# A change to a kernel

A Trainium2 kernel in raw Bass for eight cores. Each change is traced through the code before it is run; then its result is given, and at the end why.

## The inputs

From the reference program:

~~~python
D_MODEL = 1024
BATCH = 8
SEQ = 2048
DEPTH = 4
DEC_BATCH = 128
DEC_SEQ = 4
PAST_LEN = 16384
PAGE_SIZE = 128
EPS = 1e-6
N_A = (DEPTH + 1) // 2
N_B = DEPTH // 2
CHUNK = 128
D_V = 2 * D_MODEL
H_A = 8
HD_A = D_V // H_A
POOL_WINDOWS = (2, 4, 8, 16)
N_POOL_GROUPS = len(POOL_WINDOWS)
GD_B = D_MODEL // N_POOL_GROUPS
POOL_BUF = max(POOL_WINDOWS) - 1
D_FF = 2816
CONV_W = 3
kernel_name = "hybrid_gmlp_pool_convffn_step"
def setup_inputs(seed: int = 0) -> dict:
    key = jax.random.key(seed)
    ks = jax.random.split(key, 20)
    f32 = jnp.float32
    nrm = lambda k, shape, s: jax.random.normal(k, shape, f32) * s
    return {
        "x_prompt": nrm(ks[0], (BATCH, SEQ, D_MODEL), 1.0),
        "x_sample": nrm(ks[1], (DEC_BATCH, DEC_SEQ, D_MODEL), 1.0),
        "state_pool": nrm(ks[2], (N_B, DEC_BATCH, POOL_BUF, D_MODEL), 1.0),
        "state_ffn_conv": nrm(ks[3], (DEPTH, DEC_BATCH, CONV_W - 1, D_FF), 0.5),
        "norm_mix": 1.0 + nrm(ks[4], (DEPTH, D_MODEL), 0.05),
        "norm_ffn": 1.0 + nrm(ks[5], (DEPTH, D_MODEL), 0.05),
        "norm_final": 1.0 + nrm(ks[6], (D_MODEL,), 0.05),
        "w_in_a": nrm(ks[7], (N_A, D_MODEL, 2 * D_V), D_MODEL ** -0.5),
        "g_v_a": 1.0 + nrm(ks[8], (N_A, D_V), 0.05),
        "w_s_a": nrm(ks[9], (N_A, H_A, CHUNK, CHUNK), CHUNK ** -0.5),
        "b_s_a": 1.0 + nrm(ks[10], (N_A, H_A, CHUNK), 0.05),
        "w_out_a": nrm(ks[11], (N_A, D_V, D_MODEL), D_V ** -0.5),
        "w_pool_b": nrm(ks[12], (N_B, N_POOL_GROUPS, GD_B, GD_B), GD_B ** -0.5),
        "scale_b": 1.0 + nrm(ks[13], (N_B, D_MODEL), 0.1),
        "w_gate": nrm(ks[14], (DEPTH, D_MODEL, D_FF), D_MODEL ** -0.5),
        "w_val": nrm(ks[15], (DEPTH, D_MODEL, D_FF), D_MODEL ** -0.5),
        "conv_w": nrm(ks[16], (DEPTH, CONV_W, D_FF), CONV_W ** -0.5),
        "conv_b": nrm(ks[17], (DEPTH, D_FF), 0.01),
        "w_down": nrm(ks[18], (DEPTH, D_FF, D_MODEL), D_FF ** -0.5),
    }
~~~

## The kernel

This version passes the check below. Parts that the changes do not touch are left out, as marked.

~~~python
import numpy as np
from contextlib import ExitStack
import concourse.bass as bass
import concourse.mybir as mybir
from concourse.bass_utils import run_bass_kernel_spmd
F32 = mybir.dt.float32
BF16 = mybir.dt.bfloat16
I32 = mybir.dt.int32
AF = mybir.ActivationFunctionType
ALU = mybir.AluOpType
N_CORES = 8
D = 1024
# ... lines 13 to 15 left out
SEQ = 2048
NSEQ = 16
NG = 2
NP = 1024
NS = 32
NT = NP + NS
TB = [0, 384, 768, 1056]
TW = [384, 384, 288]
KC = 8
FC = 22
# ... lines 26 to 35 left out
def cols(tt):
    return slice(TB[tt], TB[tt + 1])
# ... lines 38 to 45 left out
class Plan:
# ... lines 47 to 49 left out
        self.num = {}
        self.ready = {}
# ... lines 52 to 65 left out
    def up(self, sig, key=None, by=1):
        self.value[sig] = self.value.get(sig, 0) + by
        self.num[sig, key] = self.value[sig]
        return sig, self.value[sig]
    def job(self, name, cost=0.0, **f):
        j = Job(name, f)
        self.jobs.append(j)
        self.clock += cost
        return j
    def at(self, t, fn):
        self.later.append((t, self.nlater, fn))
        self.nlater += 1
        self.later.sort(key=lambda x: (x[0], x[1]))
    def after(self, d, fn):
        self.at(self.clock + d, fn)
# ... lines 81 to 107 left out
        self.stream.append(dict(key=key, name=name, idx=idx, c0=c0, cw=cw, nk=nk, nb=nk * cw * 2))
# ... lines 109 to 120 left out
            u["sem"] = f"d_ring{self.pos % NRS}"
# ... lines 122 to 139 left out
def make_plan():
    p = Plan()
    up, after, at = p.up, p.after, p.at
    stg_free = [None, None, None]
    for g in range(NG):
        for l in range(DEPTH):
            j = l // 2
            if l % 2 == 0:
                for u in range(4):
                    p.unit(("U", g, l, u), "w_in_a", j, u * 512, 512, KC)
                for u in range(4):
                    p.unit(("V", g, l, u), "w_in_a", j, DV + u * 512, 512, KC)
                for q in range(4):
                    p.unit(("O", g, l, q), "w_out_a", j, q * 256, 256, EC)
            else:
                p.unit(("P", g, l), "w_pool_b", j, 0, 256, KC)
            for u in range(6):
                cw = min(512, DFF - u * 512)
                p.unit(("G", g, l, u), "w_gate", l, u * 512, cw, KC)
                p.unit(("A", g, l, u), "w_val", l, u * 512, cw, KC)
            for dc in range(KC):
                p.unit(("D", g, l, dc), "w_down", l, dc * 128, 128, FC)
    def load_x(g, c):
        buf, k = ("xq", c - 3) if g == 0 and 3 <= c < 6 else ("xs", c % 3)
        p.job("load_x", g=g, c=c, buf=buf, k=k)
        up(f"d_{buf}{k}", (g, c), 16)
    def x_in(g, c, alone=False):
        j = p.job("x_in", 1.15, g=g, c=c, alone=alone)
        up("xt", (g, c))
        p.give(j, p.oldest_pair())
        if alone:
            up("xsq", (g, c))
            return j
        up("xTb", (g, c))
# ... lines 174 to 179 stand in the diff
        p.given_back(j.banks, p.ready["xT", j["g"], j["c"]])
    def y_turn(g, c, sid):
        k = c % 3
        free = stg_free[k] if g + 1 < NG else None
        j = p.job("y_turn", 1.0, g=g, c=c, sid=sid, free=free, k0=0)
        up("yt", (g, c))
        p.give(j, p.oldest_pair())
        y_leave(g, c, j)
# ... lines 188 to 196 left out
    def y_last(sid, stats):
# ... lines 198 to 204 left out
        for j in lo:
            p.held.difference_update(j.banks)
            hi = p.job("y_turn", 0.1, g=NG - 1, c=j["c"], sid=sid, free=None, k0=KC - 1)
            hi.banks = j.banks
            up("yt", (NG - 1, j["c"]))
            y_leave(NG - 1, j["c"], hi)
        y_turn(NG - 1, 8, sid)
    def tok_stats(sid, tt, toks, groups, own):
        j = p.job("tok_stats", 0.15 * len(toks), sid=sid, tt=tt, toks=toks, groups=groups, own=own)
        up("tok", (sid, tt))
# ... lines 215 to 217 left out
            up("yrs", (sid, tt))
            return
        p.given_back(j.banks, up("tokin", (sid, tt)))
        up("nws", (sid, tt))
    def norm_steps(sid, to, tt, gidx, dcs, done, of_x=False):
# ... lines 223 to 229 stand in the diff
            up("ssq", (sid, tt))
            box.append(b)
        def s2():
            p.job("rstd", sid=sid, tt=tt, bank=box[0])
            p.held.remove(box[0])
            p.given_back(box, up("ln", (sid, tt)))
            up("rstd", (sid, tt))
        def s3(i):
            p.job("hn", sid=sid, to=to, tt=tt, gidx=gidx, k0=2 * i, of_x=sid[1] if of_x else None)
            up("hn", (to, 2 * i, tt))
            p.ready[to, tt] = up("hn", (to, 2 * i + 1, tt))
# ... lines 241 to 243 left out
    def x_norm(g, to, tt):
        return ("x", g), to, tt, 0, range(KC)
    def x_done(to, tt):
        return lambda: p.tags.add(("h", to, tt))
    def std_norm(sid, to, tt, gidx, d0, dcs, done, of_x=False):
        s1, s2, s3 = norm_steps(sid, to, tt, gidx, dcs, done, of_x)
        after(d0, s1)
        after(d0 + 1.5, s2)
        for i in range(3):
            after(d0 + 3.8 + 1.6 * i, lambda i=i: s3(i))
        after(d0 + 8.6, lambda: s3(3))
    def residual(sid, dc, tt, sq, pl=None):
        up("res", (sid, dc, tt))
        if sq and 2 <= dc < 7:
            up("fold", (sid, dc - 1, tt))
        if sq:
            up("sq", (sid, dc, tt))
        if sq == "last":
            up("yg", (sid, dc, tt))
        if sq == "pool":
            up("xg", (sid, dc, tt))
    def pool_tile(g, l, sid, tt, done):
# ... lines 266 to 269 left out
        def stats():
            toks = [(i, c * 128, span(c)[1]) for i, c in enumerate(chunks)]
            if tt == 2:
                toks.append((3, NP - 15, 47))
            tok_stats(sid, tt, toks, [(128, 0, 3)] if tt < 2 else [(128, 0, 2), (NS, 2, 3), (47, 3, 4)], False)
            if tt == 2:
                p.job("h47", sid=sid, l=l)
                up("h47", sid)
# ... lines 278 to 282 left out
        def hist():
# ... lines 284 to 286 left out
            if tt == 1:
                jb = p.job("hist", 0.4, sid=sid)
                up("hist", sid)
                p.give(jb, [p.oldest()])
                p.given_back(jb.banks, up("pmB", sid))
            if tt == 2:
                after(6.0, rows)
        def rows():
            jb = p.job("rows", 1.7, g=g, j=j, sid=sid, free=stg_free[1])
            up("rows", sid)
# ... lines 297 to 299 left out
        def o(q):
            for ec in (2 * q, 2 * q + 1):
                jb = p.job("po", 0.3, g=g, j=j, l=l, sid=sid, psid=psid, ec=ec, tt=tt)
                up("po", (sid, ec, tt))
                p.give(jb, [p.oldest()])
                p.given_back(jb.banks, up("res", (psid, ec, tt)))
                up("sq", (psid, ec, tt))
            if q == 3 and tt == 2:
                p.release(("P", g, l), ("po", p.num["po", (sid, 7, 2)]))
# ... lines 309 to 311 left out
            if q == 3:
                std_norm(psid, sid + 1, tt, 4 + l, 2.0, range(KC), done)
        after(2.5, stats)
        for i, (c, h) in enumerate([(c, h) for h in range(2) for c in chunks]):
            after(8.0 + 1.0 * i, lambda c=c, h=h: z(c, h))
        after(13.1, hist)
        for q in range(4):
            after(16.0 + 1.8 * q, lambda q=q: o(q))
    def tile_done(g, l, sid, tt, nxt):
        done = lambda: p.tags.add(("h", sid + 1, tt))
        if nxt == "final":
            cs = range(3 * tt, 3 * tt + 3)
            stats = lambda: tok_stats(sid, tt, [(i, c * 128, span(c)[1]) for i, c in enumerate(cs)], [(128, 0, 3)] if tt < 2 else [(128, 0, 2), (NS, 2, 3)], True)
            if g + 1 == NG and tt == 2:
                after(0.0, lambda: y_last(sid, stats))
# ... lines 327 to 339 stand in the diff
                for i in range(4):
                    after(21.5 + 1.4 * i, lambda i=i: s3(i))
            else:
                for c in cs:
                    after(1.3 + 2.0 * (c % 3), lambda c=c: y_turn(g, c, sid))
# ... lines 345 to 351 left out
    def conv_load(g, l):
        p.job("conv_load", g=g, l=l, n=ncv[0])
# ... lines 354 to 361 left out
    def conv_out(g, l, sid):
        free = [(f"d_cout{ci}", p.value.get(f"d_cout{ci}", 0)) for ci in range(3)]
        j = p.job("conv_out", 0.7, g=g, l=l, sid=sid, free=free)
# ... lines 365 to 375 left out
    def pvd_turn():
        j = p.job("pvd_turn", 0.0)
# ... lines 378 to 390 left out
    def one(name, sig, by=1):
# ... lines 392 to 412 left out
    def gmlp(g, l, sid):
# ... lines 414 to 490 left out
        def stat_samp():
            jb = p.job("stat_samp", 0.3, sid=sid)
            up("samp", sid)
# ... lines 494 to 503 left out
        after(2.4, stat_samp)
        after(5.0, lambda: s_part(7))
        after(14.0, s_last)
        after(9.5, v_out)
        after(3.0, lambda: conv_load(g, l))
        after(20.0, conv_turn)
        for half in range(2):
            for tt in range(3):
                for dc in range(4 * half, 4 * half + 4):
# ... lines 513 to 515 left out
                    jb = p.job("o", TW[tt] / 150.0, u=u, sid=sid, dc=dc, tt=tt)
# ... lines 517 to 519 left out
                    p.given_back(jb.banks, ("res", p.num["res", (sid, dc, tt)]))
# ... lines 521 to 525 left out
    def ffn(g, l, sid, nxt):
        if l % 2:
            steps = [(fc, tt) for us in ((0, 1), (2,), (3,), (4,), (5,)) for tt in range(3) for u in us for fc in range(4 * u, min(4 * u + 4, FC))]
        else:
            steps = [(fc, tt) for tts in ((0, 1), (2,)) for u in (0, 1) for tt in tts for fc in range(4 * u, 4 * u + 4)]
            steps += [(fc, tt) for u in range(2, 6) for tt in range(3) for fc in range(4 * u, min(4 * u + 4, FC))]
        vbank = {}
        if nxt == "final":
            def ahead():
# ... lines 535 to 542 stand in the diff
            p.require(("h", sid, tt))
            ug, ua = p.ensure(("G", g, l, fc // 4)), p.ensure(("A", g, l, fc // 4))
            gb = p.oldest()
            p.held.add(gb)
            ab = p.oldest()
            p.held.add(ab)
            vbank[i] = ab
            jb = p.job("gate", (TW[tt] + (2 if tt else 0)) / 300.0, u=ug, g=g, l=l, sid=sid, i=i, fc=fc, tt=tt)
# ... lines 551 to 553 left out
            jv = p.job("val", TW[tt] / 300.0, u=ua, sid=sid, i=i, fc=fc, tt=tt)
            s = up("val", (sid, i))
            p.give(jv, [ab])
            if tt == 2 and (fc % 4 == 3 or fc == FC - 1):
# ... lines 558 to 563 left out
        def prod(i):
# ... lines 565 to 568 left out
            p.num["mTt", (sid, tt)] = p.num["mT", (sid, i)]
# ... lines 570 to 578 left out
        after(4.0, lambda: conv_out(g, l, sid))
        if g == NG - 1:
            after(12.0, lambda: prompt_out(l, sid))
        if nxt == "pool":
            after(6.0, lambda: conv_load(g, l + 1))
            after(30.0, conv_turn)
        if nxt == "final":
            p.job("warm", sid=sid)
            up("warm", sid)
        sq = {"final": "fin" if g + 1 < NG else "last", "std": "std", "pool": "pool"}[nxt]
# ... lines 589 to 591 left out
        for dc, tt in order:
# ... lines 593 to 664 left out
    sid = 0
# ... lines 666 to 674 left out
def build_program():
# ... lines 676 to 680 left out
    x_prompt = din("x_prompt", [SEQ, D])
    x_sample = din("x_sample", [NSEQ * 4, D])
# ... lines 683 to 711 left out
    num, ready = plan.num, plan.ready
    def at(sig, key=None):
        return sig, num[sig, key]
    es = ExitStack()
    with es:
# ... lines 717 to 721 left out
        def alloc(name, shape, dt, off=None):
            nb = int(np.prod(shape[1:])) * (4 if dt in (F32, I32) else 2)
            if off is None:
                off = cursor[0]
                cursor[0] = al(off + nb)
            assert off + nb <= base + ARENA_BYTES, (name, off + nb - base, ARENA_BYTES)
            return nc.alloc_sbuf_tensor_at(name, list(shape), dt, offset=off), off, al(off + nb)
        xT, _, _ = alloc("xT", [128, KC, NT], F32)
        ring, _, _ = alloc("ring", [128, RING // 2], BF16)
        ident, _, _ = alloc("ident", [128, 128], F32)
        maskT, _, _ = alloc("maskT", [128, 128], F32)
        onesb, _, _ = alloc("onesb", [128, 128], BF16)
        epsb, _, _ = alloc("epsb", [128, 1], F32)
        pvd, _, _ = alloc("pvd", [128, KC, 12], F32)
        pvf, _, _ = alloc("pvf", [128, FC, 16], F32)
        msmf, _, _ = alloc("msmf", [128, 8, 32], F32)
        msmp, _, _ = alloc("msmp", [128, 8, 32], BF16)
        brow, _, _ = alloc("brow", [128, 2, 8, 32], BF16)
        browM, _, _ = alloc("browM", [128, 2, 512], BF16)
        band, _, _ = alloc("band", [128, 4, BANDW], BF16)
        zl, _, _ = alloc("zl", [128, 2, D], BF16)
        convhist, _, _ = alloc("convhist", [128, DEPTH, FC, 2], F32)
        rstd, _, _ = alloc("rstd", [128, NT], F32)
        stg, _, _ = alloc("stg", [128, 2, D], F32)
        vstat, _, _ = alloc("vstat", [128, 4, 4], F32)
        nwt, _, _ = alloc("nwt", [128, 2], F32)
        ASb, o_ASb, _ = alloc("ASb", [128, FC, 8, 6], F32)
        ysx, _, _ = alloc("ysx", [128, D], F32, o_ASb)
        cin, _, _ = alloc("cin", [128, 3, 128], F32)
        cout, _, _ = alloc("cout", [128, 3, 128], F32)
        junk, _, _ = alloc("junk", [128, 1024], BF16)
        nws, _, _ = alloc("nws", [128, 3, 4], F32)
        hB, _, e_hB = alloc("hB", [128, KC, NT], BF16, cursor[0])
        UB, _, e_UB = alloc("UB", [128, EC, NT], BF16, e_hB)
        gvb, _, e_gvb = alloc("gvb", [128, DV], F32, e_UB)
        wsf, _, e_wsf = alloc("wsf", [128, 8, 128], F32, e_gvb)
        wsp, _, e_wsp = alloc("wsp", [128, 2, 8 * 128], BF16, e_wsf)
        vsb, _, e_vsb = alloc("vsb", [128, DV], F32, e_wsp)
        vb, _, e_vb = alloc("vb", [128, 2, DV], BF16, e_vsb)
        sel, _, e_sel = alloc("sel", [128, 4, 32], F32, e_vb)
        gvs, _, _ = alloc("gvs", [128, 512], F32, e_sel)
        mT, _, e_mT = alloc("mT", [128, FC, NT], BF16, e_hB)
        cb, _, e_cb = alloc("cb", [128, 4, 384], F32, e_mT)
        cst, _, _ = alloc("cst", [128, FC * 16], F32, e_mT)
        sqb, _, e_sqb = alloc("sqb", [128, 2, KC, 384], BF16, e_cb)
        h47, _, e_h47 = alloc("h47", [128, KC, 47], F32, e_sqb)
# ... lines 768 to 773 stand in the diff
        def sq_of(tt, kc, own):
            if own:
                return hB[:, kc, cols(tt)]
            if tt == 2 and kc < 2:
                return sqx[:, kc, :]
# ... lines 779 to 784 stand in the diff
                return xs[0:n, c % 3, :]
            return ysx[0:n, :] if c % 3 == 2 else stg[0:n, c % 3, :]
        psum = es.enter_context(nc.psum_tensor("psum", [128, 4096], F32))
        def bank(b, c0=0, c1=512):
            return psum[:, b * 512 + c0: b * 512 + c1]
        def pair(b, n=1024):
            return psum[:, b * 512:b * 512 + n]
        sem = {s: es.enter_context(nc.semaphore("s_" + s)) for s in plan.value}
# ... lines 793 to 798 left out
            def wait_ge(self, sig, value):
                if self.seen.get(sig, 0) < value:
                    self.h.wait_ge(sem[sig], value)
                    self.seen[sig] = value
# ... lines 803 to 807 left out
        def tensor_program():
# ... lines 809 to 813 left out
            def x_in(j):
                g, c = j["g"], j["c"]
                n = span(c)[1]
                name, k = xs_slot(g, c)
                pe.wait_ge(*at(f"d_{name}{k}", (g, c)))
                pe.wait_ge(*at("d_ident"))
                bank_free(j)
                pv = pair(j.banks[0]).rearrange("p (k c) -> p k c", c=128)
                for kc in range(KC):
                    i = tr(pv[:, kc, 0:n], xbuf[name][0:n, k, kc * 128:(kc + 1) * 128], ident[0:n, 0:n])
                i.then_inc(sem["xt"], 1)
            def y_turn(j):
                g, c = j["g"], j["c"]
                col0, n = span(c)
                if g + 1 < NG:
                    pe.wait_ge(*at("res", (j["sid"], 7, c // 3)))
                else:
                    pe.wait_ge(*at("yg", (j["sid"], 7, c // 3)))
                bank_free(j)
                pv = pair(j.banks[0])
                for kc in range(j["k0"], KC):
                    i = tr(pv[0:n, kc * 128:(kc + 1) * 128], xT[:, kc, col0:col0 + n], ident[:])
                i.then_inc(sem["yt"], 1)
            def y_lo(j):
                c = j["c"]
                col0, n = span(c)
                pe.wait_ge(*at("yg", (j["sid"], KC - 2, c // 3)))
# ... lines 841 to 844 left out
            def tok_stats(j):
# ... lines 846 to 848 left out
                pe.wait_ge(*at("sq", (sid, 7, tt)))
# ... lines 850 to 854 left out
                ins.then_inc(sem["tok"], 1)
            def ssq(j):
# ... lines 857 to 860 left out
                pe.wait_ge(*j["src"])
# ... lines 862 to 865 left out
            def pvd_turn(j):
# ... lines 867 to 888 left out
            def conv_out(j):
# ... lines 890 to 894 left out
            def prompt_out(j):
                pe.wait_ge("mT", num["mTt", (j["sid"], 2)])
# ... lines 897 to 907 left out
            def u(j):
                tt, ec = j["tt"], j["ec"]
                w = wview(j["u"])
                pe.wait_ge(*ready[j["sid"], tt])
# ... lines 912 to 917 left out
            def v(j):
                c, h = j["c"], j["h"]
                col0, n = span(c)
                pe.wait_ge(*ready[j["sid"], c // 3])
# ... lines 922 to 929 left out
            def v_samp(j):
                pe.wait_ge(*ready[j["sid"], 2])
# ... lines 932 to 937 left out
            def stat_samp(j):
# ... lines 939 to 943 left out
                i.then_inc(sem["samp"], 1)
# ... lines 945 to 979 left out
            def gate(j):
# ... lines 981 to 984 left out
                pe.wait_ge(*ready[j["sid"], tt])
# ... lines 986 to 999 left out
            def d_lo(j):
                dc, tt = j["dc"], j["tt"]
                w = wview(j["u"])
                pe.wait_ge("mT", num["mTt", (j["sid"], tt)])
# ... lines 1004 to 1007 left out
            def d(j):
                dc, tt = j["dc"], j["tt"]
                w = wview(j["u"])
                pe.wait_ge("mT", num["mTt", (j["sid"], tt)])
# ... lines 1012 to 1020 left out
            def z(j):
# ... lines 1022 to 1028 left out
                for q in range(2):
                    for cc in range(2):
                        kc = 4 * h + 2 * q + cc
                        i = mm(bank(j.banks[0], q * 256, (q + 1) * 256)[0:n, :], lhsT=hB[:, kc, col0:col0 + n], rhs=w[:, kc, :], start=(cc == 0), stop=(cc == 1))
                i.then_inc(sem["z"], 1)
            def hist(j):
# ... lines 1035 to 1040 left out
                i.then_inc(sem["hist"], 1)
            def rows(j):
                pe.wait_ge(*at("h47", j["sid"]))
                bank_free(j)
                b = j.banks[0]
                for kc in range(KC):
                    i = tr(psum[0:47, b * 512 + kc * 128:b * 512 + (kc + 1) * 128], h47[:, kc, :], ident[:])
                i.then_inc(sem["rows"], 1)
            def po(j):
                g, jj, ec, tt, sid = j["g"], j["j"], j["ec"], j["tt"], j["sid"]
                wpv = wview(plan.units["P", g, j["l"]])
                gi, c0 = ec // 2, 3 * tt
                mms = []
                if tt > 0:
                    mms.append((0, 16, z_rows(c0 - 1, ec), band[:, gi, 128:144]))
                elif g > 0:
                    pe.wait_ge(*at("zl", jj))
                    mms.append((0, 16, zl[:, jj, ec * 128:(ec + 1) * 128], band[:, gi, 128:144]))
                for c in range(c0, min(c0 + 3, 8)):
                    wd = 144 if (c < c0 + 2 and c < 7) else 128
                    b0 = 144 if (g == 0 and c == 0) else 0
                    mms.append(((c - c0) * 128, wd, z_rows(c, ec), band[:, gi, b0:b0 + wd]))
                    if b0:
                        mms.append((0, 16, z_rows(c, ec), band[:, gi, 288:304]))
                if tt == 2:
                    pe.wait_ge(*at("pmB", sid))
                    mms.append((256, NS, z_rows(8, ec), band[0:NS, gi, 336:336 + NS]))
                    for cc in range(2):
                        mms.append((256, NS, wpv[:, 2 * gi + cc, (ec % 2) * 128:(ec % 2 + 1) * 128], pmB[:, 2 * gi + cc, :]))
                pe.wait_ge(*at("d_band"))
                pe.wait_ge(*at("zc", (sid, c0 + 2, ec // 4)))
# ... lines 1072 to 1074 left out
                i.then_inc(sem["po"], 1)
            work = dict(x_in=x_in, y_turn=y_turn, y_lo=y_lo, tok_stats=tok_stats, ssq=ssq, pvd_turn=pvd_turn, pvf_turn=pvf_turn, conv_turn=conv_turn,
                        conv_out=conv_out, prompt_out=prompt_out, ws_turn=ws_turn, u=u, v=v, v_samp=v_samp, stat_samp=stat_samp, s=s, o=o, gate=gate, val=val,
                        d_lo=d_lo, d=d, z=z, hist=hist, rows=rows, po=po)
            for j in plan.jobs:
                if j.name in work:
                    work[j.name](j)
        def scalar_program():
# ... lines 1083 to 1087 left out
            def ident_load(j):
                nc.scalar.dma_start(out=ident[:], in_=c_ident).then_inc(sem["d_ident"], 16)
            def x_in(j):
                g, c = j["g"], j["c"]
                col0, n = span(c)
                a.wait_ge(*at("xt", (g, c)))
                pv = pair(j.banks[0]).rearrange("p (k c) -> p k c", c=128)
                if j["alone"]:
                    act(out=hB[:, :, col0:col0 + n], in_=pv[:, :, 0:n], func=AF.Square).then_inc(sem["xsq"], 1)
                    return
# ... lines 1098 to 1103 stand in the diff
                pv = pair(j.banks[0]).rearrange("p (k c) -> p k c", c=128)
                act(out=xT[:, :, col0:col0 + n], in_=pv[:, :, 0:n], func=AF.Copy).then_inc(sem["xTa"], 1)
            def warm(j):
                a.wait_ge(*at("ones", 1))
                act(out=nwt[:, 0:1], in_=epsb[:, 0:1], func=AF.Ln).then_inc(sem["warm"], 1)
            def tok_stats(j):
# ... lines 1110 to 1115 left out
                a.wait_ge(*at("tok", (sid, tt)))
# ... lines 1117 to 1123 left out
            def y_turn(j):
                g, c = j["g"], j["c"]
                n = span(c)[1]
                if g + 1 < NG:
                    return
                if c >= 3:
                    a.wait_ge(*at(f"d_y{c % 3}", (g, c - 3)))
                a.wait_ge(*at("yt", (g, c)))
                a.wait_ge(*at("yrs", (j["sid"], c // 3)))
                act(out=y_slot(g, c)[:, 512:D], in_=bank(j.banks[1])[0:n, :], func=AF.Copy, scale=nws[0:n, 2, c % 3:c % 3 + 1]).then_inc(sem["youtb"], 1)
            def rstd_(j):
# ... lines 1135 to 1137 left out
                act(out=rstd[:, cols(tt)], in_=bank(j["bank"], 0, TW[tt]), func=AF.Ln, bias=epsb[:, 0:1], scale=1.0 / D).then_inc(sem["ln"], 1)
                a.wait_ge(*at("ln", (sid, tt)))
                act(out=rstd[:, cols(tt)], in_=rstd[:, cols(tt)], func=AF.Exp, scale=-0.5).then_inc(sem["rstd"], 1)
            def square(sid, dc, tt, out):
                a.wait_ge(*at("res", (sid, dc, tt)))
                act(out=out, in_=xT[:, dc, cols(tt)], func=AF.Square).then_inc(sem["sq"], 1)
            def o(j):
                square(j["sid"], j["dc"], j["tt"], hB[:, j["dc"], cols(j["tt"])])
            def d(j):
                sid, dc, tt, sq = j["sid"], j["dc"], j["tt"], j["sq"]
                if sq in ("std", "fin", "last"):
                    square(sid, dc, tt, hB[:, dc, cols(tt)])
                    if sq == "last":
                        act(out=xT[:, dc, cols(tt)], in_=xT[:, dc, cols(tt)], func=AF.Copy, scale=pvd[:, dc, 8:9]).then_inc(sem["yg"], 1)
                elif sq == "pool":
                    if tt == 2 and dc >= 2:
                        a.wait_ge(*at("tok", (sid, 0)))
                    square(sid, dc, tt, sq_of(tt, dc, False))
                    a.wait_ge(*at("pvd"))
                    act(out=hB[:, dc, cols(tt)], in_=xT[:, dc, cols(tt)], func=AF.Copy, scale=pvd[:, dc, j["l"] + 1:j["l"] + 2]).then_inc(sem["xg"], 1)
            def po(j):
                square(j["psid"], j["ec"], j["tt"], hB[:, j["ec"], cols(j["tt"])])
            def z(j):
                sid, tt, c, h = j["sid"], j["tt"], j["c"], j["h"]
                col0, n = span(c)
                if c == 8:
                    out = mT[0:NS, 18 + 2 * h:20 + 2 * h, 768:1024]
                    inn = bank(j.banks[0])[0:NS, :].rearrange("p (a b) -> p a b", b=256)
# ... lines 1166 to 1171 left out
            def hist(j):
                a.wait_ge(*at("hist", j["sid"]))
                act(out=pmB[:, :, :], in_=bank(j.banks[0], 0, KC * NS).rearrange("p (k c) -> p k c", c=NS), func=AF.Copy).then_inc(sem["pmB"], 1)
            def rows(j):
# ... lines 1176 to 1178 left out
                a.wait_ge(*at("rows", sid))
# ... lines 1180 to 1183 left out
            def conv_turn(j):
# ... lines 1185 to 1187 left out
                act(out=ASb[:, :, :, 0:2], in_=bank(j.banks[0], 0, FC * 16).rearrange("p (f s r) -> p f s r", s=8, r=2), func=AF.Copy).then_inc(sem["as0"], 1)
            def conv_out(j):
# ... lines 1190 to 1194 left out
            def prompt_out(j):
                a.wait_ge(*j["free"])
                a.wait_ge(*at("pro", j["sid"]))
                act(out=cout[0:2 * FC, 0, :], in_=bank(j.banks[0], 0, 128)[0:2 * FC, :], func=AF.Copy).then_inc(sem["proc"], 1)
            def bias_rows(j):
# ... lines 1200 to 1203 left out
                        act(out=browM[32 * n:32 * n + 1, jj, :].rearrange("o (h r i) -> o h r i", r=2, i=128),
                            in_=stg[32 * n:32 * n + 1, 0, jj * 256:(jj + 1) * 256].rearrange("o (h i) -> o h i", i=128).unsqueeze(2).broadcast_to([1, 2, 2, 128]), func=AF.Copy)
                    for n in range(4):
                        i = act(out=brow[32 * n:32 * n + 1, jj, :, :].rearrange("o h (s i) -> o h s i", i=4),
                                in_=stg[32 * n:32 * n + 1, 0, 512 + 32 * jj:544 + 32 * jj].rearrange("o (h i) -> o h i", i=4).unsqueeze(2).broadcast_to([1, 8, 8, 4]), func=AF.Copy)
# ... lines 1209 to 1214 stand in the diff
                sid, c, h = j["sid"], j["c"], j["h"]
                n = span(c)[1]
                hs = slice(h * 1024, (h + 1) * 1024)
                if c > 0:
                    a.wait_ge(*at("vb", (sid, c - 1, h)))
# ... lines 1220 to 1224 left out
                act(out=junk[0:n, :], in_=vsb[0:n, hs], func=AF.Square, scale=DV ** -0.5, accum_out=vstat[0:n, c % 2, h:h + 1]).then_inc(sem["vsq"], 1)
# ... lines 1226 to 1232 left out
            def v_samp(j):
# ... lines 1234 to 1240 left out
                act(out=junk[:, 0:512], in_=vsb[:, 0:512], func=AF.Square, scale=DV ** -0.5, accum_out=vstat[:, 0, 0:1]).then_inc(sem["vsq"], 1)
            def conv(j):
                sid, i, fc, tt, l, g, b = j["sid"], j["i"], j["fc"], j["tt"], j["l"], j["g"], j["bank"]
                nt, cu = TW[tt], i % 4
                npr = nt if tt < 2 else NP - TB[2]
                if ("fold", (sid - 1, 5, 2)) in num:
# ... lines 1247 to 1258 left out
            def prod(j):
                sid, i, tt = j["sid"], j["i"], j["tt"]
                nt, cu = TW[tt], i % 4
                a.wait_ge(*at("conv", (sid, i)))
                act(out=cb[:, cu, 0:nt], in_=cb[:, cu, 0:nt], func=AF.Silu).then_inc(sem["silu"], 1)
            def cst_(j):
                sid = j["sid"]
                a.wait_ge(*at("cb", (sid, 65)))
# ... lines 1267 to 1273 stand in the diff
                if j.name == "z":
                    last_z[0] = num["zc", (j["sid"], j["c"], j["h"])]
                if j.name in work:
                    work[j.name](j)
        def vector_program():
# ... lines 1279 to 1311 left out
            def x_in(j):
                if j["alone"]:
                    return
                g, c = j["g"], j["c"]
                col0, n = span(c)
                v.wait_ge(*at("xt", (g, c)))
                pv = pair(j.banks[0]).rearrange("p (k c) -> p k c", c=128)
# ... lines 1319 to 1324 stand in the diff
                v.wait_ge(*at("yt", (g, c)))
                v.wait_ge(*at("yrs", (j["sid"], c // 3)))
                if j["free"]:
                    v.wait_ge(*j["free"])
                if g + 1 < NG and c % 3 == 2:
                    v.wait_ge(*at("cst", j["sid"]))
                if g + 1 == NG:
                    if c >= 3:
                        v.wait_ge(*at(f"d_y{c % 3}", (g, c - 3)))
                    ts_(out=y_slot(g, c)[:, 0:512], in0=bank(j.banks[0])[0:n, :], scalar1=nws[0:n, 2, c % 3:c % 3 + 1], scalar2=None, op0=ALU.mult).then_inc(sem["yout"], 1)
                    return
                v.wait_ge(*at("d_gfin", g))
                stt(out=y_slot(g, c), in0=pair(j.banks[0])[0:n, :], scalar=nws[0:n, 2, c % 3:c % 3 + 1], in1=gfin[0:n, :], op0=ALU.mult, op1=ALU.mult).then_inc(sem["yout"], 1)
            def tok_stats(j):
# ... lines 1339 to 1344 left out
                v.wait_ge(*at("tok", (sid, tt)))
# ... lines 1346 to 1350 left out
            def hn(j):
                tt, to = j["tt"], j["to"]
                v.wait_ge(*at("pvd"))
                if j["of_x"] is not None:
                    for c in range(3 * tt, 3 * tt + 3):
                        v.wait_ge(*ready["xT", j["of_x"], c])
                v.wait_ge(*at("rstd", (j["sid"], tt)))
                for kc in (j["k0"], j["k0"] + 1):
                    stt(out=hB[:, kc, cols(tt)], in0=xT[:, kc, cols(tt)], scalar=pvd[:, kc, j["gidx"]:j["gidx"] + 1], in1=rstd[:, cols(tt)],
                        op0=ALU.mult, op1=ALU.mult).then_inc(sem["hn"], 1)
            def add(sid, dc, tt, b):
                tt_(out=xT[:, dc, cols(tt)], in0=bank(b, 0, TW[tt]), in1=xT[:, dc, cols(tt)], op=ALU.add).then_inc(sem["res"], 1)
            def fold(sid, dc, tt, where):
                acc = fold_acc(tt)
                mine = sq_of(tt, dc, where)
                v.wait_ge(*at("sq", (sid, dc, tt)))
# ... lines 1367 to 1378 left out
            def d(j):
                sid, dc, tt, sq = j["sid"], j["dc"], j["tt"], j["sq"]
# ... lines 1381 to 1384 left out
            def h47_(j):
                T0 = NP - 15
                v.wait_ge(*at("res", (j["sid"], 7, 2)))
                tt_(out=h47[:, :, :], in0=xT[:, :, T0:NT], in1=pvd[:, :, j["l"]:j["l"] + 1].broadcast_to([128, KC, 47]), op=ALU.mult).then_inc(sem["h47"], 1)
            def po(j):
                ec, tt, jj = j["ec"], j["tt"], j["j"]
                v.wait_ge(*at("po", (j["sid"], ec, tt)))
                stt(out=xT[:, ec, cols(tt)], in0=bank(j.banks[0], 0, TW[tt]), scalar=pvd[:, ec, 9 + jj:10 + jj], in1=xT[:, ec, cols(tt)],
                    op0=ALU.mult, op1=ALU.add).then_inc(sem["res"], 1)
            def pvd_turn(j):
# ... lines 1395 to 1440 left out
            def stat_samp(j):
                sid = j["sid"]
                v.wait_ge(*at("samp", sid))
# ... lines 1444 to 1454 left out
            def s(j):
# ... lines 1456 to 1461 left out
                else:
                    s_in = psum[:, DV:2 * DV].rearrange("p (u x) -> p u x", x=512)[:, :, 0:4 * NS].rearrange("p u (q t) -> p u q t", t=NS)
                    uv = UB[:, :, col0:col0 + n].rearrange("p (u q) t -> p u q t", q=4)
                tt_(out=uv, in0=s_in, in1=uv, op=ALU.mult).then_inc(sem["su"], 1)
            def conv(j):
                sid, i, fc, tt, l, b = j["sid"], j["i"], j["fc"], j["tt"], j["l"], j["bank"]
                nt, cu = TW[tt], i % 4
                npr = nt if tt < 2 else NP - TB[2]
# ... lines 1470 to 1481 left out
                stt(out=cv, in0=ASb[:, fc, :, 0:4], scalar=w[0], in1=cv, op0=ALU.mult, op1=ALU.add)
                cp(out=convhist[:, l, fc, :], in_=bank(b, npr, npr + 2)).then_inc(sem["conv"], 1)
            def prod(j):
                sid, i, fc, tt = j["sid"], j["i"], j["fc"], j["tt"]
                nt, cu = TW[tt], i % 4
# ... lines 1487 to 1493 stand in the diff
                if j.name in work:
                    work[j.name](j)
        def gpsimd_program():
            q = Engine(nc.gpsimd)
            dma = nc.gpsimd.dma_start
# ... lines 1499 to 1501 left out
            def wload(j):
# ... lines 1503 to 1505 left out
                elif u["key"] == ("U", 0, 0, 1):
                    q.wait_ge(*at("rstd", (("x", 0), 0)))
# ... lines 1508 to 1511 left out
                src = weights[u["name"]][u["idx"]].rearrange("(k p) f -> p k f", p=128)[:, :, u["c0"]:u["c0"] + u["cw"]]
                dma(out=wview(u), in_=src).then_inc(sem[u["sem"]], 16)
            def hist_load(j):
                sq0 = j["g"] * 8
                q.wait_ge(*at("d", (j["sid"], 7, 0)))
                dma(out=mT[0:120, 18:22, 0:256], in_=state_pool[j["j"], sq0 * 15:(sq0 + 8) * 15, :].rearrange("r (a b) -> r a b", b=256)).then_inc(sem["d_hist"], 16)
# ... lines 1518 to 1520 left out
            def band_load(j):
                dma(out=band[:], in_=c_band.rearrange("p (a b) -> p a b", b=BANDW)).then_inc(sem["d_band"], 16)
            work = dict(start=start, wload=wload, hist_load=hist_load, setup_pool=setup_pool, band_load=band_load)
            for j in plan.jobs:
                if j.name in work:
                    work[j.name](j)
        def sync_program():
            sp = Engine(nc.sync)
            dma = nc.sync.dma_start
            def x_rows(g, c):
                return x_prompt[g * NP + c * 128:g * NP + (c + 1) * 128, :] if c < 8 else x_sample[g * NS:(g + 1) * NS, :]
            def load_x(j):
                g, c, k = j["g"], j["c"], j["k"]
                if g == 0 and c >= 6:
                    sp.wait_ge(*plan.units["U", 0, 0, 0]["landed"])
                    sp.wait_ge(*at("xt", (0, c - 6)))
                elif g > 0 and c < 3:
                    sp.wait_ge(*at("tok", (4, 2)))
# ... lines 1539 to 1544 stand in the diff
            def y_turn(j):
                g, c = j["g"], j["c"]
                n = span(c)[1]
                dst = y_prompt[g * NP + c * 128:g * NP + c * 128 + 128, :] if c < 8 else y_sample[g * NS:(g + 1) * NS, :]
                sp.wait_ge(*at("yout", (g, c)))
                if g + 1 < NG:
                    dma(out=dst, in_=y_slot(g, c)).then_inc(sem[f"d_ys{c % 3}"], 16)
                else:
                    sp.wait_ge(*at("youtb", (g, c)))
                    dma(out=dst, in_=y_slot(g, c)).then_inc(sem[f"d_y{c % 3}"], 16)
            def rows(j):
                jj, sq0 = j["j"], j["g"] * 8
                sp.wait_ge(*at("rowc", j["sid"]))
                dma(out=pool_sample[jj].rearrange("(s r) d -> s r d", r=15)[sq0:sq0 + 8, 11:15, :], in_=stg[15:47, 1, :]).then_inc(sem["d_rows"], 16)
                if j["g"] == NG - 1:
                    dma(out=pool_prompt[jj, :, :], in_=stg[0:15, 1, :]).then_inc(sem["d_rows"], 16)
            def conv_load(j):
                r0, n = j["g"] * 16, j["n"]
                if n > 0:
                    sp.wait_ge(*at("cvt", n - 1))
                else:
                    sp.wait_ge(*at("pvf_t"))
                for ci, f0, nf in BLOCKS:
                    dma(out=cin[0:nf * 16, ci, :], in_=state_ffn[j["l"], r0:r0 + 16, f0 * 128:(f0 + nf) * 128].rearrange("r (f c) -> f r c", c=128)).then_inc(sem[f"d_cin{ci}"], 16)
            def conv_out(j):
                r0 = j["g"] * 16
                sp.wait_ge(*at("cout", j["sid"]))
                for ci, f0, nf in BLOCKS:
                    dma(out=conv_sample[j["l"], r0:r0 + 16, f0 * 128:(f0 + nf) * 128].rearrange("r (f c) -> f r c", c=128), in_=cout[0:nf * 16, ci, :]).then_inc(sem[f"d_cout{ci}"], 16)
            def prompt_out(j):
                sp.wait_ge(*at("proc", j["sid"]))
                dma(out=conv_prompt[j["l"], :, :].rearrange("r (f c) -> f r c", c=128), in_=cout[0:2 * FC, 0, :]).then_inc(sem["d_cout0"], 16)
            def pvf_load(j):
                for ci, f0, nf in BLOCKS:
                    dma(out=cin[0:12 * nf, ci, :], in_=conv_w[:, f0 * 128:(f0 + nf) * 128].rearrange("r (f c) -> r f c", c=128)).then_inc(sem[f"d_cin{ci}"], 16)
                    dma(out=cin[12 * nf:16 * nf, ci, :], in_=conv_b[:, f0 * 128:(f0 + nf) * 128].rearrange("r (f c) -> r f c", c=128)).then_inc(sem[f"d_cvb{ci}"], 16)
            def carry(j):
                sp.wait_ge(*at("v", (0, 2, 1)))
                for jj in range(2):
                    dma(out=pool_sample[jj].rearrange("(s r) d -> s r d", r=15)[:, 0:11, :],
                        in_=state_pool[jj].rearrange("(s r) d -> s r d", r=15)[:, 4:15, :]).then_inc(sem["d_carry"], 16)
            def bias_load(j):
                for n in range(4):
                    dma(out=stg[32 * n:32 * n + 1, 0, 0:512].rearrange("o (j x) -> o j x", x=256), in_=b_s_a[:, n * 256:(n + 1) * 256].unsqueeze(0)).then_inc(sem[f"d_bias{n}"], 16)
                for n in range(4):
                    dma(out=stg[32 * n:32 * n + 1, 0, 512:576].rearrange("o (j h i) -> o j h i", h=8, i=4),
                        in_=b_s_a.rearrange("j (h i) -> j h i", i=128)[:, :, 0:4].unsqueeze(0)).then_inc(sem[f"d_bias{4 + n}"], 16)
            def mask_load(j):
                dma(out=maskT[:], in_=c_maskT).then_inc(sem["d_mask"], 16)
            def gvb_load(j):
                sid = j["sid"]
                if sid == 6 or sid == 0:
                    sp.wait_ge(*at("xt", (0, 5)))
                if sid > 0:
                    sp.wait_ge(*at("d", (sid - 1, 7, 2)))
                dma(out=gvb[:], in_=g_v_a[j["j"]].partition_broadcast(128)).then_inc(sem["d_gvb"], 16)
            def gvs_load(j):
                sp.wait_ge(*at("v", (j["sid"], 1, 1)))
                for u in range(4):
                    dma(out=gvs[32 * u:32 * u + 32, :], in_=g_v_a[j["j"], u * 512:(u + 1) * 512].partition_broadcast(32)).then_inc(sem["d_gvs"], 16)
            def ws_load(j):
                sp.wait_ge(*j["free"])
                dma(out=stg[:, 1, :].rearrange("p (h j) -> p h j", j=128), in_=w_s_a[j["j"]].rearrange("h i j -> i h j")).then_inc(sem["d_ws"], 16)
            def msm_load(j):
                sid = j["sid"]
                sp.wait_ge(*at("msm0"))
                if ("msmp", sid - 3) in num:
                    sp.wait_ge(*at("msmp", sid - 3))
                sp.wait_ge(*at("wsf", (sid, 1)))
                for s in range(8):
                    dma(out=msmf[4 * s:4 * s + 4, :, 4 * s:4 * s + 4], in_=wsf[0:4, :, 0:4]).then_inc(sem["d_msm"], 16)
            def v_out(j):
                sr0 = j["g"] * NS
                sp.wait_ge(*at("vout", j["sid"]))
                for u in range(4):
                    dma(out=gmlp_v[j["j"], sr0:sr0 + NS, u * 512:(u + 1) * 512], in_=stg[32 * u:32 * u + 32, 0, 0:512]).then_inc(sem["d_vout"], 16)
            def gfin_load(j):
# ... lines 1622 to 1628 stand in the diff
                if j.name in work:
                    work[j.name](j)
            for s, total in plan.value.items():
                if s.startswith("d_"):
                    sp.wait_ge(s, total)
# ... lines 1634 to 1661 left out
def make_in_maps(inputs, n_cores=N_CORES):
# ... lines 1663 to 1675 left out
    xp = f(inputs["x_prompt"]); xs = f(inputs["x_sample"])
    sp = f(inputs["state_pool"]); sf = f(inputs["state_ffn_conv"])
# ... lines 1678 to 1701 left out
~~~

## The check

Each version is built for the chip and then run in the instruction-level simulator with its race detector on. The run must end, and the outputs must be finite and agree with the reference within bounds. A version can fail by a data race, a semaphore race, a deadlock, NaN or inf, wrong values, a read of memory that it has not written, or a refusal by the build. The simulator fills memory that was never written with NaN and refuses most reads of bytes that still belong to an earlier tile.

## Change 1, to the kernel above

~~~diff
--- before.py
+++ after.py
@@ -174,6 +174,18 @@
         up("xsqa", (g, c))
         p.ready["xT", g, c] = up("xT", (g, c))
         p.given_back(j.banks, p.ready["xT", g, c], up("xsq", (g, c)))
+    def load_xb(tt):
+        p.job("load_xb", tt=tt)
+        up("d_xb", tt, (768, 768, 576)[tt])
+    def x_blk(to, tt):
+        p.job("x_blk", tt=tt)
+        for kc in range(KC):
+            s = up("xblk", (tt, kc))
+        for c in range(3 * tt, 3 * tt + 3):
+            p.ready["xT", 1, c] = s
+        for kc in range(KC):
+            up("xbsq", (tt, kc))
+        p.num["xsq", (1, 3 * tt + 2)] = p.num["xbsq", (tt, KC - 1)]
     def x_copy(j):
         p.job("x_copy", g=j["g"], c=j["c"]).banks = j.banks
         p.ready["xT", j["g"], j["c"]] = up("xTa", (j["g"], j["c"]))
@@ -223,7 +235,7 @@
         box = []
         def s1():
             j = p.job("ssq", 0.16 * len(dcs), sid=sid, tt=tt, dcs=dcs,
-                      src=("xsq", p.num["xsq", (sid[1], 3 * tt + 2)]) if of_x else ("sq", p.num["sq", (sid, 7, tt)]))
+                      src=("xsq" if sid[1] == 0 else "xbsq", p.num["xsq", (sid[1], 3 * tt + 2)]) if of_x else ("sq", p.num["sq", (sid, 7, tt)]))
             b = p.oldest()
             p.held.add(b)
             p.give(j, [b])
@@ -327,13 +339,15 @@
                 return
             after(2.4 if g + 1 < NG else 1.2, stats)
             if g + 1 < NG:
-                def change(c):
-                    y_turn(g, c, sid)
-                    x_in(g + 1, c)
-                    if c < 6:
-                        load_x(g + 1, c + 3)
+                if tt == 0:
+                    load_xb(1)
+                def swap():
+                    x_blk(sid + 1, tt)
+                    if tt == 0:
+                        load_xb(2)
                 for c in cs:
-                    after((3.4 if tt < 2 else 5.0) + 4.6 * (c % 3), lambda c=c: change(c))
+                    after((3.4 if tt < 2 else 5.0) + 2.8 * (c % 3), lambda c=c: y_turn(g, c, sid))
+                after(11.0, swap)
                 s1, s2, s3 = norm_steps(*x_norm(g + 1, sid + 1, tt), x_done(sid + 1, tt), True)
                 after(18.0, s1)
                 after(19.5, s2)
@@ -535,8 +549,7 @@
                 if g + 1 < NG:
                     p.job("gfin_load", g=g, sid=sid)
                     up("d_gfin", g, 16)
-                    for c in range(3):
-                        load_x(g + 1, c)
+                    load_xb(0)
             after(30.0, ahead)
         def gate(i):
             fc, tt = steps[i]
@@ -768,6 +781,8 @@
         pmB, _, e_pmB = alloc("pmB", [128, KC, NS], BF16, e_h47)
         sqx, _, _ = alloc("sqx", [128, 2, 288], BF16, e_pmB)
         xs, _, e_xs = alloc("xs", [128, 3, D], F32, e_cb)
+        xl, _, _ = alloc("xl", [128, KC, 384], F32, e_cb)
+        mTf, _, _ = alloc("mTf", [128, FC, NT // 2], F32, e_hB)
         xq, _, _ = alloc("xq", [128, 3, D], F32, e_UB)
         gfin, _, _ = alloc("gfin", [128, D], F32, e_xs)
         xbuf = {"xs": xs, "xq": xq}
@@ -779,6 +794,10 @@
             return sqb[:, tt % 2, kc, 0:TW[tt]]
         def fold_acc(tt):
             return cb[:, 1 + tt, 0:TW[tt]]
+        def x_land(tt, kc):
+            if tt == 1:
+                return mTf[:, 6 + 2 * kc:8 + 2 * kc, 0:192]
+            return xl[:, kc, 0:TW[tt]]
         def y_slot(g, c):
             n = span(c)[1]
             if g + 1 == NG:
@@ -1098,6 +1117,11 @@
                 act(out=hB[:, 0:4, col0:col0 + n], in_=pv[:, 0:4, 0:n], func=AF.Square).then_inc(sem["xsqa"], 1)
                 a.wait_ge(*at("xTb", (g, c)))
                 act(out=hB[:, 4:8, col0:col0 + n], in_=pv[:, 4:8, 0:n], func=AF.Square).then_inc(sem["xsq"], 1)
+            def x_blk(j):
+                tt = j["tt"]
+                for kc in range(KC):
+                    a.wait_ge(*at("xblk", (tt, kc)))
+                    act(out=hB[:, kc, cols(tt)], in_=xT[:, kc, cols(tt)], func=AF.Square).then_inc(sem["xbsq"], 1)
             def x_copy(j):
                 g, c = j["g"], j["c"]
                 col0, n = span(c)
@@ -1209,6 +1233,8 @@
                 i.then_inc(sem["brow"], 1)
             def u(j):
                 tt, ec = j["tt"], j["ec"]
+                if j["sid"] == 6 and tt == 0 and ec >= 6:
+                    a.wait_ge(*at("xblk", (1, KC - 1)))
                 a.wait_ge(*at("u", (j["sid"], ec, tt)))
                 act(out=UB[:, ec, cols(tt)], in_=bank(j.banks[0], 0, TW[tt]), func=AF.Gelu_apprx_tanh).then_inc(sem["gelu"], 1)
             def v(j):
@@ -1267,7 +1293,7 @@
                 a.wait_ge(*at("mT", (sid, 64)))
                 act(out=cst[:, :].rearrange("p (f s r) -> p f s r", s=8, r=2), in_=ASb[:, :, :, 4:6], func=AF.Copy).then_inc(sem["cst"], 1)
             last_z = [0]
-            work = dict(warm=warm, ident_load=ident_load, x_in=x_in, x_copy=x_copy, tok_stats=tok_stats, y_turn=y_turn, rstd=rstd_, o=o, d=d, po=po, z=z, hist=hist, rows=rows,
+            work = dict(warm=warm, ident_load=ident_load, x_in=x_in, x_blk=x_blk, x_copy=x_copy, tok_stats=tok_stats, y_turn=y_turn, rstd=rstd_, o=o, d=d, po=po, z=z, hist=hist, rows=rows,
                         zl=zl_copy, conv_turn=conv_turn, conv_out=conv_out, prompt_out=prompt_out, bias_rows=bias_rows, u=u, v=v, wsp=wsp_, v_samp=v_samp,
                         conv=conv, prod=prod, cst=cst_)
             for j in plan.jobs:
@@ -1319,6 +1345,15 @@
                 cp(out=xT[:, 4:8, col0:col0 + n], in_=pv[:, 4:8, 0:n]).then_inc(sem["xTb"], 1)
                 v.wait_ge(*at("xsqa", (g, c)))
                 cp(out=xT[:, 0:4, col0:col0 + n], in_=pv[:, 0:4, 0:n]).then_inc(sem["xT"], 1)
+            def x_blk(j):
+                tt = j["tt"]
+                v.wait_ge(*at("d_xb", tt))
+                v.wait_ge(*at("yt", (0, 3 * tt + 2)))
+                for kc in range(KC):
+                    out = xT[:, kc, cols(tt)]
+                    if tt == 1:
+                        out = out.rearrange("p (h x) -> p h x", x=192)
+                    nc.vector.transpose(out=out, in_=x_land(tt, kc)).then_inc(sem["xblk"], 1)
             def y_turn(j):
                 g, c = j["g"], j["c"]
                 n = span(c)[1]
@@ -1487,7 +1522,7 @@
                 v.wait_ge(*at("val", (sid, i)))
                 v.wait_ge(*at("silu", (sid, i)))
                 tt_(out=mT[:, fc, cols(tt)], in0=cb[:, cu, 0:nt], in1=bank(j["bank"], 0, nt), op=ALU.mult).then_inc(sem["mT"], 1)
-            work = dict(x_in=x_in, y_turn=y_turn, tok_stats=tok_stats, hn=hn, o=o, d=d, h47=h47_, po=po, pvd_turn=pvd_turn,
+            work = dict(x_in=x_in, x_blk=x_blk, y_turn=y_turn, tok_stats=tok_stats, hn=hn, o=o, d=d, h47=h47_, po=po, pvd_turn=pvd_turn,
                         pvf_turn=pvf_turn, ws_turn=ws_turn, sel=sel_, spread=spread, vb=vb_, vstat=vstat_, vb_samp=vb_samp, stat_samp=stat_samp, v_out=v_out,
                         s=s, conv=conv, prod=prod)
             for j in plan.jobs:
@@ -1539,6 +1574,20 @@
                 elif g > 0:
                     sp.wait_ge(*at("xt", (g, c - 3)))
                 dma(out=xbuf[j["buf"]][0:span(c)[1], k, :], in_=x_rows(g, c)).then_inc(sem[f"d_{j['buf']}{k}"], 16)
+            def load_xb(j):
+                tt = j["tt"]
+                sp.wait_ge(*(at("tok", (4, 2)), at("d", (5, 7, 0)), at("xblk", (0, KC - 1)))[tt])
+                t0, n = NP + TB[tt], min(384, NP - TB[tt])
+                src = x_prompt[t0:t0 + n, :].rearrange("(t i) (k q j) -> t q i k j", i=32, q=4, j=32)
+                samp = x_sample[NS:2 * NS, :].rearrange("i (k q j) -> q i k j", q=4, j=32)
+                for t in range(TW[tt] // 32):
+                    for q in range(4):
+                        qs = slice(32 * q, 32 * q + 32)
+                        if tt == 1:
+                            out = mTf[qs, 6 + t // 6:22:2, (t % 6) * 32:(t % 6 + 1) * 32]
+                        else:
+                            out = xl[qs, :, t * 32:(t + 1) * 32]
+                        dma(out=out, in_=src[t, q] if t * 32 < n else samp[q]).then_inc(sem["d_xb"], 16)
             def vec_load(j):
                 for i, (src, a, b) in enumerate(((norm_mix, 0, 4), (norm_ffn, 4, 8), (norm_final, 8, 9), (scale_b, 9, 11))):
                     dma(out=stg[a:b, 1, :], in_=src).then_inc(sem[f"d_vec{i}"], 16)
@@ -1622,7 +1671,7 @@
                 sp.wait_ge(*at("rows", j["sid"] - 1))
                 sp.wait_ge(*at("po", (j["sid"] - 1, 7, 2)))
                 dma(out=gfin[:], in_=norm_final[0].partition_broadcast(128)).then_inc(sem["d_gfin"], 16)
-            work = dict(load_x=load_x, vec_load=vec_load, y_turn=y_turn, rows=rows, conv_load=conv_load, conv_out=conv_out,
+            work = dict(load_x=load_x, load_xb=load_xb, vec_load=vec_load, y_turn=y_turn, rows=rows, conv_load=conv_load, conv_out=conv_out,
                         prompt_out=prompt_out, pvf_load=pvf_load, carry=carry, bias_load=bias_load, mask_load=mask_load, gvb_load=gvb_load, gvs_load=gvs_load, ws_load=ws_load,
                         msm_load=msm_load, v_out=v_out, gfin_load=gfin_load)
             for j in plan.jobs:
~~~

### Trace

1. Hunks in order.
   - Plan, jobs `load_xb` and `x_blk`: `d_xb` grows by 768, 768, 576. `xblk` and `xbsq` grow by 8 per tile, and `ready["xT",1,c]` is redirected.
   - `norm_steps`: the `ssq` source for g=1 becomes `xbsq`.
   - `tile_done`: the per-chunk `x_in`/`load_x` goes. `load_xb(1)` is placed at tile 0, `x_blk` at +11.0, and `load_xb(2)` after `x_blk(0)`.
   - `ahead`: `load_xb(0)` replaces three `load_x`.
   - Buffers: `xl` at `e_cb`, `mTf` over `mT`, and `x_land`.
   - ScalarE: `x_blk` squares into `hB`; `u` gets a wait at sid 6.
   - VectorE: `x_blk` transposes into `xT`.
   - SP: `load_xb` DMAs and its gate. The work tables gain the new names.

2. Sizes. `xl` is 8·384·4 = 12288 bytes per partition. `xs` at the same offset is 3·1024·4 = 12288, and `sqb` there is 2·8·384·2 = 12288. The row of `mTf` is 528·4 = 2112 bytes, and that of `mT` is 1056·2 = 2112, so the views line up. No arena growth follows.

3. Layout of the loads. For `t=0, q=0`, the source `src[0,0]` is [i 32, k 8, j 32], and the destination `xl[0:32, :, 0:32]` is [32, 8, 32]. Partition 32q+i holds token i, with feature k·128+32q+j at column j. A transpose inside 32×32 blocks gives partition 32q+j, column 32t+i, which is the layout of `xT`. The Trainium skill's Vector engine page states that the VectorE transpose works in independent 32×32 blocks, so the block grid is what is wanted. It does not say whether 4-byte elements are accepted; nothing printed decides that.

4. Tile 1, middle trip. `t=7` gives `mTf[qs, 7:22:2, 32:64]`: rows 7, 9, … 21, eight rows. `x_land(1,kc)` reads rows 6+2kc and 7+2kc, columns 0:192, as two halves, and the output is viewed as 2×192. Shapes agree. Last trip: tile 2, `t=8`, where `t*32 = 256` is not below `n = 256`, so `samp[q]` is taken: sample rows 32 to 63 into columns 256:288, that is token column 1024. Correct.

5. Counts. Tile 0 has 12·4 = 48 DMAs, 48·16 = 768. Tile 1 is the same. Tile 2 has 9·4·16 = 576. Cumulative waits are 768, 1536 and 2112, matching `up("d_xb", tt, ...)`.

6. Overwrite of `xT` and `hB`. Could `x_blk(0)` overwrite what PE still reads? VectorE waits `yt (0, 2)`, and PE runs `tok_stats` (at 2.4) ahead of the `y_turn` jobs (3.4 on) with MATMULs completing in order. ScalarE writes `hB` only after `xblk`, so the old squares have been consumed too. For tile 2, stats at 2.4 precede turns at 5.0. `v.wait_ge(*at("yt", (0, 3 * tt + 2)))` closes it.

7. Readers of the new `xT`. `hn` waits `ready["xT",1,c]`, the last `xblk` of that tile, and `rstd`. `ssq` waits `xbsq` with the number stored under `"xsq", (1, 3tt+2)`; for tile 0 that is 8, the value after eight squares. Same names on both sides.

8. Landing of `load_xb(0)`. It waits `tok (4,2)`, the same gate that guarded `xs` chunks 0 to 2 over identical bytes. `load_xb(2)` reuses `xl` after `xblk (0,7)`, the completion of the last transpose reading tile 0. Closed for the bytes.

9. Landing of `load_xb(1)` in `mT` rows 6 to 21, tile 0. PE's last read of those is `d (5,7,0)`, which is waited. Rows 6 to 15 are `UB` at sid 6, and `ec >= 6` waits `xblk (1,7)`. Rows 16 to 19 fall inside `gvb` (8192 bytes after `e_UB`). `gvb_load` at sid 6 waits `xt (0,5)` and `d (5,7,2)`; neither implies that `x_blk(1)` has read rows 16 to 19. An SP `y_turn` placed after `x_blk(1)` on VectorE would order it, through `yout`. The position of `gvb_load` is in left-out lines, so this stays open.

10. Does one semaphore serve loads in flight together? `load_xb` always ends `.then_inc(sem["d_xb"], 16)`. SP's gates are `tok (4,2)`, `d (5,7,0)` and `xblk (0,7)`. None is a wait on `d_xb`.
    - Load 1 against load 0: `d (5,7,0)` comes from PE's down projection, which consumes `mT` and weights, not `xl`. Load 1 may therefore be issued before load 0 has landed, and VectorE's wait for 768 can be met by a mix of both loads' increments.
    - Load 2 against load 1: `xblk (0,7)` proves that VectorE saw 768 and transposed tile 0. VectorE has not waited for 1536 by then; that wait belongs to `x_blk(1)`, queued after `x_blk(0)`. So SP can issue load 2's 36 DMAs with some of load 1's 48 still moving, and `v.wait_ge(*at("d_xb", 1))` can be reached by increments of load 2.

11. Could the shared SP queue save this? The DMA page of the Trainium skill says that completion is not FIFO per issuing engine, and that two DMAs in flight on one semaphore can satisfy a wait before the first has landed; it calls for one semaphore per in-flight slot. The 32-partition destinations use 16 engines that finish independently. Queue order does not close the question. The replaced loads used `d_xs0` to `d_xs2`, one per slot, which kept this from arising.

12. Other uses of several DMAs on one semaphore, such as `d_msm` with eight, are incremented as one group whose total is waited. `d_xb` differs: intermediate totals are waited while later groups may be issued.

13. Progress. `load_xb(2)` stands in SP after `x_blk(0)`, which needs load 0 and `yt (0,2)`, both earlier. `load_xb(1)` needs only PE's `d`. No cycle appears in the printed lines.

14. Weighing. Data layout, counts and consumers hold. The fault that does not depend on left-out lines is the shared `d_xb`: waits for 768 and 1536 can be met by different loads' increments, with no edge between them. It is met at `x_blk(0)` or `x_blk(1)`, ahead of the possible `gvb` overlap, which would count as a data race. The forecast is a semaphore race; the fp32 block transpose leaves some chance of a build refusal.

Verdict before the run: it fails with a semaphore race (chance of passing: 13 in 100).

### Result

The version failed with a semaphore race.

~~~text
SemaphoreRace: DVE (I-30569) waits for semaphore $214 s_d_xb >= 768, which can be met by SP (I-34739) (incremented it to 16), SP (I-34740) (incremented it to 32), SP (I-34741) (incremented it to 48), SP (I-34742) (incremented it to 64), SP (I-34743) (incremented it to 80), SP (I-34744) (incremented it to 96), SP (I-34745) (incremented it to 112), SP (I-34746) (incremented it to 128), SP (I-34747) (incremented it to 144), SP (I-34748) (incremented it to 160), SP (I-34749) (incremented it to 176), SP (I-34750) (incremented it to 192), SP (I-34751) (incremented it to 208), SP (I-34752) (incremented it to 224), SP (I-34753) (incremented it to 240), SP (I-34754) (incremented it to 256), SP (I-34755) (incremented it to 272), SP (I-34756) (incremented it to 288), SP (I-34757) (incremented it to 304), SP (I-34758) (incremented it to 320), SP (I-34759) (incremented it to 336), SP (I-34760) (incre
~~~

## Trying a fix

Step 10 found it: DVE I-30569 is the wait of `x_blk(0)` for `s_d_xb >= 768`, and SP I-34739 onward, in a list cut at I-34760, add 16 each. Each tile needs its own semaphore. Step 9's open `gvb` edge gets its wait too.

~~~diff
--- before.py
+++ after.py
@@ -177,5 +177,5 @@
     def load_xb(tt):
         p.job("load_xb", tt=tt)
-        up("d_xb", tt, (768, 768, 576)[tt])
+        up(f"d_xb{tt}", tt, (768, 768, 576)[tt])
     def x_blk(to, tt):
         p.job("x_blk", tt=tt)
@@ -1348,5 +1348,5 @@
             def x_blk(j):
                 tt = j["tt"]
-                v.wait_ge(*at("d_xb", tt))
+                v.wait_ge(*at(f"d_xb{tt}", tt))
                 v.wait_ge(*at("yt", (0, 3 * tt + 2)))
                 for kc in range(KC):
@@ -1588,5 +1588,5 @@
                         else:
                             out = xl[qs, :, t * 32:(t + 1) * 32]
-                        dma(out=out, in_=src[t, q] if t * 32 < n else samp[q]).then_inc(sem["d_xb"], 16)
+                        dma(out=out, in_=src[t, q] if t * 32 < n else samp[q]).then_inc(sem[f"d_xb{tt}"], 16)
             def vec_load(j):
                 for i, (src, a, b) in enumerate(((norm_mix, 0, 4), (norm_ffn, 4, 8), (norm_final, 8, 9), (scale_b, 9, 11))):
@@ -1647,4 +1647,6 @@
                 if sid > 0:
                     sp.wait_ge(*at("d", (sid - 1, 7, 2)))
+                if sid == 6:
+                    sp.wait_ge(*at("xblk", (1, KC - 1)))
                 dma(out=gvb[:], in_=g_v_a[j["j"]].partition_broadcast(128)).then_inc(sem["d_gvb"], 16)
             def gvs_load(j):
~~~

Each of the three waits now asks for the full total of its own semaphore, 768, 768 or 576, so no other load can fill it, and the closing loop over `d_` names follows. Two more semaphores are needed; `$214` leaves likely room. The new `gvb` wait would deadlock only if `x_blk(1)` needed a later SP job, which is unlikely. Another data race behind the first message remains the main risk. Chance of passing: 72 in 100.

The patched version passed the check.

The run confirms that a semaphore per load closes the reported race, in the simulator and not on a chip. This cures the fault and leaves load 1 free to be in flight with load 0 or with load 2; load 2 still waits for `xblk (0,7)`, so load 0 has landed before it is issued. The `gvb` wait was never tested alone: whether it is needed rests on left-out lines, so it may be extra order, and it can hold back `gvb_load` at sid 6. The room above `$214` was a guess.

## Why change 1 failed

The deciding rule is the one that step 11 takes from the Trainium skill's DMA page. Between groups of DMAs on one semaphore, an increment that a wait for an intermediate total did not count is safe only when it is ordered after that wait, or after the increments that the wait counted. Before the change, `d_xs0` to `d_xs2` supplied this by slot. A chip could be harmed: the DMA page reports stale reads on trn2 from such sharing. How often this kernel's timing would expose it is not run.

The trace in hindsight. The forecast was right. Step 10 decided it: "Load 1 may therefore be issued before load 0 has landed", with no gate on `d_xb`. Steps 5 and 10 hold when recounted: totals of 768, 1536 and 2112, and 36 DMAs in load 2. So does step 9: `gvb`, at 8192 bytes over rows of 2112, covers the tile 0 parts of rows 16 to 19.

The passing run settles the doubt of steps 3 and 14, since the fp32 block transpose was built and gave right values in the simulator. Step 9 left the `gvb` overlap open on left-out lines. No message shows that it was real, but the patched version closes it with `sp.wait_ge(*at("xblk", (1, KC - 1)))` for `sid == 6`.

To carry over. When a change puts successive groups of DMAs on one semaphore and waits for intermediate totals, check that each later group's issue is ordered after the wait for the earlier total, or after the increments which that wait counts, or give each group its own semaphore; an unrelated gate or the shared queue does not do it.
